# A change to a kernel

A Trainium2 kernel in Tile. Each change is traced through the code before it is run; then its result is given, and at the end why.

## The inputs

From the reference program:

~~~python
D_MODEL = 1024
BATCH = 1
SEQ = 256
DEPTH = 2
N_EVEN = (DEPTH + 1) // 2
N_ODD = DEPTH // 2
NORM_EPS = 1e-6
F32 = jnp.float32
GLA_HEADS = 4
GLA_DK = D_MODEL // 16
GLA_DV = D_MODEL // 8
GLA_RANK = 16
GLA_TAU = 16.0
GLA_CHUNK = 64
GLA_SIZES = (GLA_HEADS * GLA_DK, GLA_HEADS * GLA_DK, GLA_HEADS * GLA_DV, GLA_HEADS * GLA_DV, GLA_RANK)
GLA_COLS = 2 * GLA_HEADS * GLA_DK + 2 * GLA_HEADS * GLA_DV + GLA_RANK
RWKV_HEADS = 8
RWKV_N = 64
RWKV_WIDTH = RWKV_HEADS * RWKV_N
RWKV_LORA_W = 64
RWKV_LORA_A = 64
RWKV_LORA_G = 128
RWKV_CHUNK = 16
RWKV_DECAY_SCALE = 0.6065306597126334
RWKV_GN_EPS = RWKV_N * 1e-5
RWKV_L2_EPS = 1e-12
RWKV_SIZES = (RWKV_WIDTH, RWKV_LORA_W, RWKV_WIDTH, RWKV_WIDTH, RWKV_LORA_A, RWKV_LORA_G)
RWKV_COLS = 3 * RWKV_WIDTH + RWKV_LORA_W + RWKV_LORA_A + RWKV_LORA_G
AB_COLS = GLA_COLS + RWKV_COLS
LRU_WIDTH = D_MODEL // 2
LRU_BLOCKS = 4
LRU_BLOCK = LRU_WIDTH // LRU_BLOCKS
LRU_C = 8.0
LRU_CONV = 4
MLSTM_HEADS = 4
MLSTM_CONV = 4
def setup_inputs(seed=0):
    out = dict(first_inputs(seed))
    for name, value in second_inputs(seed + 1).items():
        if name != "x":
            out[name + "_2"] = value
    return out
def setup_inputs(seed=0):
    import zlib
    import numpy as np
    out = dict(_drawn_inputs(seed))
    spreads = {}
    factors = {'mem_norm_g': 4.593,
     'rwkv_k_k': 8.0,
     'rwkv_ln_g': 2.947,
     'lru_gate_b': 8.0,
     'mlstm_norm_g': 3.288,
     'norm_xattn_g': 5.324,
     'hgrn_lb_2': 3.476,
     'hgrn_norm_w_2': 3.215,
     'g_post_ffn_2': 3.926,
     'b_gu_2': 8.0,
     'b_down_2': 8.0}
    for name, (base, spread) in spreads.items():
        noise = np.random.default_rng([zlib.crc32(name.encode()), seed]).standard_normal(out[name].shape)
        drawn = base * np.exp(spread * noise) if base else spread * noise
        out[name] = jnp.asarray(drawn.astype(out[name].dtype))
    for name, factor in factors.items():
        out[name] = (out[name] * factor).astype(out[name].dtype)
    return out
~~~

## The kernel

This version passes the check below. Parts that the changes do not touch are left out, as marked.

~~~python
import math
from contextlib import ExitStack
import numpy as np
import concourse.bass as bass
import concourse.tile as tile
from concourse import mybir
F32 = mybir.dt.float32
F32R = mybir.dt.float32r
BF16 = mybir.dt.bfloat16
I32 = mybir.dt.int32
AF = mybir.ActivationFunctionType
OP = mybir.AluOpType
# ... lines 13 to 29 left out
SPL = 2
GA, GN = 2, 2
WARM = {
    "lt1": 4,
    "lg1": 14,
    "y": 14,
}
LAG = 2
MJ = 3
RK, BP = (0, 5)
RINGB = 6
KVB = 8
BLKB = 24
ORDER = (("small", 4), ("lp", 1), ("cp", 1), ("hlp", 3), ("hbp", 10), ("rawp", 5))
RKN = [(1, 0), (1, 2)]
SGB, SLB = 2, 2
WH = 1
KQ = 2
XR = "sv"
HP = {}
LRUP = "034"
MO = 0
TO = 0
# ... lines 53 to 58 stand in the diff
PRE = (0, 0, 2, 2, 3, 3)
D = 1024
T = 256
DFF = 2752
NFB = 22
NE = 32
RW = 1552
EPS = 1e-6
NEG = -1e30
def _cols(v):
    v = np.asarray(v).reshape(-1)
    n = -(-v.size // 128)
    out = np.zeros((n * 128,), v.dtype)
    out[: v.size] = v
    return out.reshape(n, 128).T
def _pvec(I):
    mu = I["rwkv_mu"][0]
    parts = []
    def add(name, arr):
        parts.append((name, arr))
    for l in range(2):
        add(f"g_mix{l}", _cols(I["norm_mix_g"][l]))
        add(f"g_xa{l}", _cols(I["norm_xattn_g"][l]))
# ... lines 82 to 165 left out
def _consts0():
# ... lines 167 to 169 left out
    return _pack([
        ("ident", (p == q).astype(f)),
# ... lines 172 to 182 left out
    q = np.arange(96) % 32
    cap = np.where(q < 2, 64, np.where(q < 17, 96, 32))
    row = lambda a: np.broadcast_to(a[None, :], (128, 96)).astype(f)
    return _pack([
        ("rid", row(q)),
        ("off", row(cap + 64 * (np.arange(96) // 32))),
        ("iota16", np.broadcast_to(np.arange(16)[None, :], (128, 16)).astype(f)),
    ])
def _pack(parts):
    off, o = {}, 0
    for n, a in parts:
        off[n] = (o, a.shape[1])
        o += a.shape[1]
    return np.ascontiguousarray(np.concatenate([a for _, a in parts], 1)), off
class Net:
    def __init__(self, tc, ctx, dr, offs):
        self.tc, self.ctx, self.dr, self.nc = tc, ctx, dr, tc.nc
        self.offs = offs
        self.queue, self.loads, self.after, self.ahead = {}, [], None, None
        self.nada = 0
        nc = self.nc
        ec = ctx.enter_context
# ... lines 205 to 211 stand in the diff
        self.half = self.kp.tile([128, 16], F32, name="mhalf")
        nc.gpsimd.memset(self.half, -0.5)
        self.h = self.load_rows(self.dr["x"][0], "h", keep=True)
        self.c0 = self.kp.tile([128, self.dr["consts0"].shape[1]], F32, name="c0")
        nc.sync.dma_start(self.c0, self.dr["consts0"])
        self.ident = self.C0("ident")
        self.ones = self.C0("ones")
    def C0(self, name):
        o, w = self.offs["consts0"][name]
        return self.c0[:, o:o + w]
    def router_w(self):
        nc = self.nc
        self.wr = self.lp.tile([128, 8, NE], F32, name="wr")
        nc.sync.dma_start(self.wr, self.dr["w_router_2"][0].rearrange("(k p) e -> p k e", p=128))
        self.br = self.lp.tile([128, NE], F32, name="br")
        row = self.cp.tile([1, NE], F32, name="brow")
        nc.sync.dma_start(row, self.dr["b_router_2"][0:1, :])
        ps = self.ps("rb")
        for k in range(8):
            self.mm(ps[0:1, 0:NE], self.modc[:, 2, k:k + 1], self.wr[:, k, :], start=(k == 0), stop=(k == 7))
        nc.vector.tensor_tensor(row, ps[0:1, 0:NE], row, op=OP.add)
        ps = self.ps("rb")
# ... lines 234 to 236 left out
    def open1(self, ctx):
        tc, ec = self.tc, ctx.enter_context
        self.psum = ec(tc.tile_pool(name="psum", bufs=8, space=bass.MemoryType.PSUM))
        self.nd = 4
        for n, k in ORDER:
            setattr(self, n, ec(tc.tile_pool(name=n, bufs=k)))
# ... lines 243 to 262 left out
    def blk(self, name, dt=F32):
        self.n += 1
        return self.blkp.tile([128, 1024], dt, tag="blk", name=f"B{name}_{self.n}")
    def ps(self, name="ps"):
        self.n += 1
        dense = name in ("pj", "vps", "mk", "mvp", "qp", "ug", "tm", "ada", "as", "accd", "mc", "bc", "rb", "wm")
        return self.psum.tile([128, 512], F32, tag="pd" if dense and self.nd else "ps",
                              bufs=self.nd if dense and self.nd else 8 - self.nd, name=f"{name}_{self.n}")
# ... lines 271 to 273 left out
    def warm(self, point):
# ... lines 275 to 277 left out
        last = next(i for i in reversed(self.nc.cur_bb.bb.instructions) if i.engine == mybir.EngineType.PE)
        a = self.ident.bitcast(BF16)
        ps = self.ps("wm")
        with self.tc.issue_after(last):
# ... lines 282 to 301 left out
    def sm(self, name, w, dt=F32, bufs=None):
# ... lines 303 to 306 left out
        kw = {} if bufs is None else {"bufs": bufs}
# ... lines 308 to 310 left out
    def wunit(self, pieces, zero=None, tile=None, rows=128):
# ... lines 312 to 321 left out
        with ExitStack() as c:
            if self.after:
                self.after[0] -= 1
                if self.after[0] < 0:
                    for i in self.after[1]:
                        c.enter_context(self.tc.issue_after(i.ins))
# ... lines 328 to 372 left out
    def token_row(self, cols, name):
        ps = self.ps("tr")
        for tt in range(2):
            self.mm(ps[:, 128 * tt:128 * tt + 128], cols[tt].to_broadcast([128, 128]), self.ident)
# ... lines 377 to 401 left out
    def scaled_T(self, xr, g):
        nc = self.nc
        xh, xl = self.new_xT("x")
        for k2 in range(4):
            ps = self.ps("tr").rearrange("p (k t) -> p k t", k=2)
            for kk, tt in (((0, 0), (0, 1), (1, 0), (1, 1)), ((0, 0), (1, 0), (0, 1), (1, 1)))[TO]:
                k = 2 * k2 + kk
                nc.tensor.transpose(ps[:, kk, tt * 128:tt * 128 + 128], xr[tt][:, k * 128:k * 128 + 128], self.ident)
# ... lines 410 to 431 left out
    def mixer0(self, xT, memkv):
# ... lines 433 to 505 left out
        c2 = -0.5 * 0.6065306597126334
        nc.vector.tensor_scalar(lw, lw, c2, c2, op0=OP.mult, op1=OP.add)
# ... lines 508 to 566 left out
        def to_tm(src, dst, eng):
            for tt in range(2):
                ps = self.ps("tt")
                for j in range(4):
                    nc.tensor.transpose(ps[:, j * 128:j * 128 + 128], src(j, tt), self.ident)
# ... lines 572 to 594 left out
        AB = [self.sm("AB", 512, bufs=2) for _ in range(2)]
# ... lines 596 to 632 left out
        tmp = self.sm("rwt", 64, bufs=2)
# ... lines 634 to 642 left out
        for dst, pat in ((X, "p l j -> p j l"), (XT, "p l j -> p l j")):
            B = self.sm("B", 512)
# ... lines 645 to 654 left out
        Y = [self.sm("Y", 512, bufs=2) for _ in range(2)]
# ... lines 656 to 659 left out
                py = h8(self.ps("py"))
# ... lines 661 to 723 left out
            py = h8(self.ps("py"))
# ... lines 725 to 755 left out
        for j2 in range(2):
            ps = self.ps("yt").rearrange("p (k t) -> p k t", k=2)
            for jj in range(2):
                j = 2 * j2 + jj
                for tt in range(2):
                    nc.tensor.transpose(ps[:, jj, ts(tt)], yn[tt][:, j * 128:j * 128 + 128], self.ident)
# ... lines 762 to 775 left out
    def gla_tiles(self):
        self.n += 1
        return [self.fb(n) for n in ("qk", "sg", "V")] + [self.small.tile([128, 256], F32, tag="alr", bufs=1, name=f"alr_{self.n}")]
# ... lines 779 to 809 left out
    def gla(self, tiles, al2, mh, ml):
# ... lines 811 to 848 left out
        for tt in range(2):
            for j in range(2):
                nc.tensor.transpose(ps[:, (2 * tt + j) * 128:(2 * tt + j) * 128 + 128], b2(kef)[:, j, tt * 128:tt * 128 + 128], self.ident)
# ... lines 852 to 866 left out
        S = [None] + [self.sm("gS", 256, bufs=3).rearrange("p (b e) -> p b e", b=2) for _ in range(3)]
# ... lines 868 to 878 left out
        on = [q4(self.sm("gon", 512)) for _ in range(2)]
# ... lines 880 to 894 left out
        for j2 in range(2):
            ps = b2(self.ps("gt"))
            for jj in range(2):
                j = 2 * j2 + jj
                for tt in range(2):
                    nc.tensor.transpose(ps[:, jj, tt * 128:tt * 128 + 128], on[j % 2][:, j // 2, tt, :], self.ident)
# ... lines 901 to 936 left out
    def xattn(self, h, l, kv):
# ... lines 938 to 952 left out
        for h2 in range(2):
# ... lines 954 to 960 left out
            for hh in range(2):
                hd = 2 * h2 + hh
                pt = self.ps("pt").rearrange("p (k t) -> p k t", k=2)
                for kt in range(2):
                    for tt in range(2):
                        nc.tensor.transpose(pt[:, kt, tt * 128:tt * 128 + 128], P[tt][:, hd, kt * 128:kt * 128 + 128], self.ident)
                PT = self.sm("PT", 512).rearrange("p (k t) -> p k t", k=2)
                nc.vector.tensor_copy(PT, pt)
# ... lines 969 to 988 left out
    def ffn(self, h, l, aside=None):
# ... lines 990 to 993 left out
        Wu, Wd = self.dr["ffn_w_up"][l], self.dr["ffn_w_down"][l]
# ... lines 995 to 1019 left out
        def down_unit(j):
            n = min(128, DFF - 128 * j)
            return self.wunit([(lambda r: r[0:n], Wd[128 * j:128 * j + n, :])], rows=n)
# ... lines 1023 to 1027 left out
        held, acts = [], {}
        for n in range(NFB + LAG):
            if n < NFB:
                acts[JO[n]] = up(JO[n])
            if aside and n == MJ:
                aside()
            if n >= LAG:
                i = JO[n - LAG]
                unit = down_unit(i)
                if n - LAG < NFB - TAIL:
                    for tt in range(2):
                        down(i, acts[i], unit, tt)
                else:
                    held.append((i, acts[i], unit))
# ... lines 1042 to 1045 left out
    def mixer1(self, xT):
# ... lines 1047 to 1126 left out
        for tt in range(2):
            nc.tensor.transpose(pq[:, tt, :], qn[:, tt * 128:tt * 128 + 128], self.ident)
# ... lines 1129 to 1131 left out
        nc.vector.tensor_tensor(dg, ch[:, 5, :].unsqueeze(2).to_broadcast([4, 4, 4]),
                                self.ident[0:4, 0:4].unsqueeze(1).to_broadcast([4, 4, 4]), op=OP.mult)
# ... lines 1134 to 1143 left out
        for j2 in range(2):
            pq_, pk_ = b2(self.ps("q_")), b2(self.ps("k_"))
            pe = b2(self.ps("se"))
            for jj in range(2):
# ... lines 1148 to 1150 left out
                self.mm(pe[:, jj, :], self.ident[0:4, j:j + 1].to_broadcast([4, 128]), fx)
# ... lines 1152 to 1176 left out
        for j in range(4):
            self.mm(pr_[j // 2][:, j % 2, :], self.ident[0:4, j:j + 1].to_broadcast([4, 128]), tmp)
# ... lines 1179 to 1229 left out
        for j2 in range(2):
            ps = b2(self.ps("ht"))
            for jj in range(2):
                j = 2 * j2 + jj
                for tt in range(2):
                    nc.tensor.transpose(ps[:, jj, tt * 128:tt * 128 + 128], h4(hn[tt])[:, j, :], self.ident)
# ... lines 1236 to 1296 left out
    def row_bc(self, src, t):
        self.nc.sync.dma_start(t, bass.AP(tensor=src.tensor, offset=src.offset, ap=[[0, 128], [1, D]]))
# ... lines 1299 to 1327 left out
    def mod_cols(self, mrow, rows):
        nc = self.nc
        mc = self.modc
        for r, parts in rows:
            pc = self.ps("mc").rearrange("p (i c) -> p i c", i=4)
            for i in range(4):
                nc.tensor.transpose(pc[:, i, :], mrow[r][:, 128 * i:128 * i + 128], self.ident)
# ... lines 1335 to 1385 left out
        self.after = [GA, (i, j), GN]
        return sq, s1
    def mod_T(self, xr, sc, sh):
        nc = self.nc
        xh, xl = self.new_xT("x")
        for k2 in range(4):
            ps = self.ps("tr").rearrange("p (k t) -> p k t", k=2)
            t = self.sm("mt", 512).rearrange("p (k t) -> p k t", k=2)
            for kk in range(2):
                k = 2 * k2 + kk
                for tt in range(2):
                    nc.tensor.transpose(ps[:, kk, tt * 128:tt * 128 + 128], xr[tt][:, k * 128:k * 128 + 128], self.ident)
# ... lines 1398 to 1403 left out
        self.last = i
        return xh, xl
    def flip(self, t, x):
        nc = self.nc
        for k2 in range(2):
            ps = self.ps("tr").rearrange("p (k t) -> p k t", k=4)
            for kk in range(4):
                k = 4 * k2 + kk
                nc.tensor.transpose(ps[:, kk, :], x[:, 128 * k:128 * k + 128], self.ident)
# ... lines 1413 to 1417 left out
    def mixer2(self, xT, mrow):
# ... lines 1419 to 1478 left out
        for tt in range(2):
            pa, pk = h4(self.ps("pa")), h4(self.ps("pk"))
            a, kt = h4(self.sm("aT", 512)), h4(self.sm("kt", 512))
            for j in range(4):
                self.mm(pa[:, j, :], b3(ke)[:, j, ts(tt)], b3(q)[:, j, ts(tt)])
                nc.tensor.transpose(pk[:, j, :], b3(kd)[:, j, ts(tt)], self.ident)
# ... lines 1485 to 1500 left out
        on = [self.sm("on", 512) for _ in range(2)]
# ... lines 1502 to 1525 left out
        def attend(tt, par, i0, ni):
# ... lines 1527 to 1539 left out
            pt = self.ps("apt").rearrange("p (a t) -> p a t", a=4)
            for i in range(ni):
                for kt in range(nk):
                    nc.tensor.transpose(pt[:, nk * i + kt, :], S[:, i, kt * 128:kt * 128 + 128], self.ident)
            PT = self.sm("aPT", 512).rearrange("p (a t) -> p a t", a=4)
            nc.vector.tensor_copy(PT, pt)
# ... lines 1546 to 1569 left out
        for j2 in range(2):
            ps = b2(self.ps("ot"))
            for jj in range(2):
                j = 2 * j2 + jj
                for tt in range(2):
                    nc.tensor.transpose(ps[:, jj, ts(tt)], h4(on[tt])[:, j, :], self.ident)
# ... lines 1576 to 1579 left out
        for j2 in range(2):
            ps = b2(self.ps("at"))
            for jj in range(2):
                j = 2 * j2 + jj
                for tt in range(2):
                    nc.tensor.transpose(ps[:, jj, ts(tt)], oa[tt][:, j * 128:j * 128 + 128], self.ident)
# ... lines 1586 to 1588 left out
    def preload(self, n):
        Wg = self.dr["w_gu_2"][0]
        for i in range(len(self.pre), min(len(self.pre) + n, NPRE)):
            self.pre.append(self.ring(Wg[i % 2, 128 * (i // 2):128 * (i // 2) + 128, :]))
# ... lines 1593 to 1601 left out
        held = []
# ... lines 1603 to 1614 left out
    def gated_add(self, x, y, gate):
# ... lines 1616 to 1636 left out
        self.id4 = self.small.tile([128, NE], F32, name="id4", bufs=1)
# ... lines 1638 to 1651 left out
        for tt in range(2):
# ... lines 1653 to 1657 left out
            lT = self.small.tile([128, 128], F32, tag="lT", name=f"lT{tt}", bufs=2)
# ... lines 1659 to 1663 left out
    def second_mix(self, x, normed, mrow):
# ... lines 1665 to 1668 left out
        with self.tc.issue_after(self.last.ins):
# ... lines 1670 to 1673 left out
        mT = self.mixer2(xT, mrow)
        y = self.dense_tm(self.dr["w_out_2"][0], mT, (4, 5, 6, 7, 0, 1, 2, 3), BK[3], self.fb)
        self.gated_add(x, y, self.gate_m)
    def C2(self, name):
        o, w = self.offs["consts2"][name]
        return self.ct2[:, o:o + w]
    def open2(self, ctx):
        tc, ec = self.tc, ctx.enter_context
        self.psum = ec(tc.tile_pool(name="psum2", bufs=8, space=bass.MemoryType.PSUM, reuse_waits="tile"))
        self.nd = 0
        self.mp = ec(tc.tile_pool(name="mp", bufs=1, reuse_waits="tile"))
        self.m2 = ec(tc.tile_pool(name="m2", bufs=2, reuse_waits="tile"))
        self.ringp = [ec(tc.tile_pool(name=f"ringp{i}", bufs=1, reuse_waits="tile")) for i in range(RINGB)]
        self.nring8 = 0
        nc = self.nc
        self.acc = [self.mt(f"acc{tt}", [128, D]) for tt in range(2)]
        self.xg = self.mt("xg", [128, 8, 128])
    def mt(self, name, shape, dt=F32):
        return self.mp.tile(shape, dt, name=name)
    def ya(self):
        return self.mt2("ya", [128, D], bufs=1)
    def mt2(self, name, shape, dt=F32, bufs=None):
# ... lines 1696 to 1707 stand in the diff
        for h, t in enumerate(ts):
            self.ring_half(t, src, h)
        return lambda c, n=512: ts[c // 1024][:, c % 1024:c % 1024 + n]
    def ring_half(self, t, src, h):
        if len(src.shape) == 2:
            s = src[:, 1024 * h:1024 * h + 1024]
        else:
            a = src.shape[1] // 2
            s, t = src[:, a * h:a * h + a, :], t.rearrange("p (a c) -> p a c", a=a)
        self.last_ring = self.nc.sync.dma_start(t, s)
    def ring8(self, src):
# ... lines 1719 to 1724 stand in the diff
            tile = self.ring_kind()
            if tile:
                ts.append([tile("ring") for _ in range(2)])
            else:
                t = self.ringt()
                ts.append([t[:, 0:1024], t[:, 1024:2048]])
        for h in range(2):
            for t, src in zip(ts, srcs):
                self.ring_half(t[h], src, h)
# ... lines 1734 to 1741 stand in the diff
        self.x = x
        self.gate = self.mt("gate", [128, 2, NE])
        mask = self.mt("mask", [128, 2, NE])
        self.posm = self.mt("posm", [128, 2, NE])
        lgs = []
        for tt in range(2):
            lg = self.lg[:, tt, :]
            mx = self.mt2("mx", [128, 8])
            nc.vector.max(mx, lg)
            gt, eq, cs = self.mt2("gw", [128, 192])[:, 0:3 * NE].rearrange("p (a e) -> a p e", a=3)
            cnt = self.mt2("cnt", [128, 1])
            nc.vector.tensor_scalar(gt, lg, mx[:, 3:4], 0.0, op0=OP.is_gt, op1=OP.add, accum_out=cnt)
            nc.vector.tensor_scalar(eq, lg, mx[:, 3:4], None, op0=OP.is_equal)
            nc.vector.tensor_tensor_scan(cs, self.ones[:, 0:NE], eq, 0.0, op0=OP.mult, op1=OP.add)
            nc.vector.tensor_scalar(cnt, cnt, -1.0, 4.0, op0=OP.mult, op1=OP.add)
            nc.vector.scalar_tensor_tensor(eq, cs, cnt, eq, op0=OP.is_le, op1=OP.mult)
            nc.vector.tensor_tensor(mask[:, tt, :], gt, eq, op=OP.add)
            lgs.append((lg, mx))
        ones, before = self.ones, self.C0("before")
        for tt in range(2):
            pp = self.ps("pp")
            if tt == 1:
# ... lines 1764 to 1792 left out
    def later(self):
        c = ExitStack()
        for i in self.mark + [self.last_ring]:
            c.enter_context(self.tc.issue_after(i.ins))
        return c
    def bias_parts(self):
# ... lines 1799 to 1801 left out
        for hf in range(2):
# ... lines 1803 to 1806 left out
            t = self.mt2("sg", [128, 512], bufs=SGB).bitcast(BF16)
# ... lines 1808 to 1826 left out
    def transposed(self, a):
        pg = self.ps("gT")
        for tt in range(2):
            self.nc.tensor.transpose(pg[0:NE, tt * 128:tt * 128 + 128], a[:, tt, :], self.ident)
# ... lines 1831 to 1841 left out
        pr, pc = self.ps("cr"), self.ps("cc")
        for tt in range(2):
            self.mm(pr[r, 0:NE], self.ones[:, r], mask[:, tt, :], start=(tt == 0), stop=(tt == 1))
            counted = self.mm(pc[r, 0:1], m3[:, tt, :], self.ones[:, 0:1], start=(tt == 0), stop=(tt == 1))
        nc.vector.tensor_copy(self.cnt, pc[r, 0:1])
        kr, kc, rk = self.mt("kr", [96, NE]), self.mt("kc", [96, 1]), self.mt("rkc", [96, 1])
        nc.vector.scalar_tensor_tensor(kr, pr[r, 0:NE], 32.0, self.C0("tie_r")[r], op0=OP.mult, op1=OP.add)
        nc.vector.scalar_tensor_tensor(kc, self.cnt, 32.0, self.C0("tie_c")[r], op0=OP.mult, op1=OP.add)
        nc.vector.tensor_scalar(kr, kr, kc, 0.0, op0=OP.is_gt, op1=OP.add, accum_out=rk)
        self.perm = self.mt("perm", [96, NE])
        nc.vector.tensor_scalar(self.perm, self.C0("iota")[r, 0:NE], rk, None, op0=OP.is_equal)
        self.sel3p = self.mt("sel3p", [128, NE], BF16)
        nc.vector.tensor_copy(self.sel3p[r], self.perm)
        pe = self.ps("er")
        ordered = self.mm(pe[:, 0:NE], self.C0("pid32")[0:NE].to_broadcast([NE, 128]), self.perm[0:NE])
        self.erow = self.mt("erow", [128, NE])
        nc.vector.tensor_copy(self.erow, pe[:, 0:NE])
        self.eidx = self.mt("eidx", [128, NE], I32)
        return [counted, ordered, nc.vector.tensor_copy(self.eidx, self.erow)]
    def permute(self, gT):
        self.gatep, self.posp = self.mt("gatep", [128, 2, NE]), self.mt("posp", [128, 2, NE])
        for t, dst in ((gT, self.gatep), (self.transposed(self.posm), self.posp)):
            for tt in range(2):
# ... lines 1865 to 1871 stand in the diff
        xg, pre = self.xg, self.pre
        def selection(pos, es, caps):
            offs = (0, caps[0])
            Dm = self.mt2("sl", [128, 512], bufs=SLB)[:, 0:256].rearrange("p (t s) -> p t s", t=2)
            for tt in range(2):
                for i in range(2):
                    nc.vector.tensor_scalar(Dm[:, tt, offs[i]:offs[i] + caps[i]], slot[:, 0:caps[i]], pos[:, tt, es[i]:es[i] + 1],
                                            self.rs[:, tt:tt + 1], op0=OP.is_equal, op1=OP.mult)
            return Dm
        def dispatch(Dm, first=False):
            nb = 4 if first else 2
            w = 8 // nb
            dps = [self.ps("dx").rearrange("p (k t) -> p k t", k=4) for _ in range(nb)]
            for db, tt in [(db, tt) for tt in range(2) for db in range(8)] if first else [(db, tt) for db in range(8) for tt in range(2)]:
                self.mm(dps[db // w][:, db % w, :], self.x[tt][:, db * 128:db * 128 + 128], Dm[:, tt, :],
                        start=(tt == 0 and (not first or db % w == 0)), stop=(tt == 1))
                if db % w == w - 1 and tt == 1:
                    self.modulate(xg, dps[db // w], db // w, w)
        pending = None
        for pair in range(NE // 2):
            first, last = pair == 0, pair == NE // 2 - 1
            if first:
                gate, pos = self.gate, self.posm
                es, caps = (0, 1), (64, 64)
                parts = ((0, 64, 0), (64, 64, 1))
                e = es
            else:
                gate, pos = self.gatep, self.posp
                es, caps = (1 + pair, NE - pair), (96, 32)
                parts = ((0, 32, 0), (32, 32, 0), (64, 32, 0), (96, 32, 1))
                with self.tc.issue_after(self.last_ring.ins):
                    e = [nc.values_load(self.eidx[0:1, q:q + 1], engines=(mybir.EngineType.SP,), min_val=0, max_val=NE - 1) for q in es]
            offs = (0, caps[0])
            if last:
                self.gate_row()
            def wg(i, k):
                if first:
                    return Wg[e[i], 128 * k:128 * k + 128, :]
# ... lines 1910 to 1921 stand in the diff
            for k in range(8):
                with ExitStack() as c:
                    if first:
                        c.enter_context(self.tc.issue_after(self.loads[-1].ins))
                        if k == 0:
                            c.enter_context(self.tc.high_priority(offset=0))
                    w = [pre.pop(0) if pre else self.ring(wg(i, k)) for i in range(2)]
                for n in range(4):
                    for o, m, i in parts:
                        with ExitStack() as c:
                            for r, kn in enumerate(RKN):
                                if first and (k, n) >= kn:
                                    c.enter_context(self.tc.issue_after(ranked[r].ins))
                            self.mm(pg[n][o:o + m], xg[:, k, o:o + m], w[i](512 * n), start=(k == 0), stop=False)
                if k == CB and pending:
                    pending()
                if first and k == RK:
                    with self.later():
                        ranked = self.rank()
                if first and k == BP:
                    with self.later(), self.tc.issue_after(ranked[2].ins):
# ... lines 1943 to 1948 stand in the diff
                    biased = self.mm(pg[n][o:o + m], sel[0:96, es[i]:es[i] + 1].to_broadcast([96, m]),
                                     self.b3[0:96, 512 * n:512 * n + 512], start=False)
            pgt = self.ps("gw")
            for tt in range(2):
                gw = self.mt2("gw", [128, 192])[:, 0:128]
                for i in range(2):
                    q = slice(es[i], es[i] + 1)
                    with self.later():
                        nc.vector.tensor_scalar(gw[:, offs[i]:offs[i] + caps[i]], slot[:, 0:caps[i]], pos[:, tt, q], gate[:, tt, q], op0=OP.is_equal, op1=OP.mult)
                with self.tc.issue_after(biased.ins):
                    nc.tensor.transpose(pgt[:, tt * 128:tt * 128 + 128], gw, self.ident)
            if last:
                GT = self.mt2("GT", [128, T])
                nc.scalar.copy(GT, pgt[:, 0:T])
                self.pa = [self.ps("cb")[:, 0:256] for _ in range(2)]
                for tt in range(2):
                    self.mm(self.pa[tt], self.ident, self.acc[tt][:, 768:1024], stop=False)
                self.warm("last")
            else:
                GT, gs = self.mt2("GT", [128, T], F32R), self.mt2("gs", [128, 1])
                nc.vector.tensor_scalar(GT, pgt[:, 0:T], 0.0, None, op0=OP.is_gt)
                nc.scalar.activation(self.mt2("gw", [128, 192]).bitcast(BF16)[:, 0:T], pgt[:, 0:T], AF.Identity, accum_out=gs)
                with self.later():
                    Dm = selection(self.posp, (2 + pair, NE - 1 - pair), (96, 32))
            acts = [self.swiglu(pg[n], pg[n + 2]) for n in range(2)]
            if not last:
                with self.tc.issue_after(biased.ins):
                    dispatch(Dm)
            aT = self.ya().rearrange("p (k s) -> p k s", k=8)
# ... lines 1978 to 1984 stand in the diff
                self.last_down(ws, aT, parts, GT)
                break
            pd = [self.ps("dn") for _ in range(2)]
            ws = [[self.ring(wd(i, u)) for i in range(2)] for u in range(4)]
            for u, w in enumerate(ws):
                for a in range(2):
                    k = 2 * u + a
                    for n in range(2):
                        for o, m, i in parts:
                            c0 = a * 1024 + 512 * n
                            self.mm(pd[n][o:o + m], aT[:, k, o:o + m], w[i](c0), start=(k == 0), stop=(k == 7))
            if pair == 6:
                self.overflow_table()
            elif pair == 8:
                self.overflow_slots()
            yh, yl = self.mt2("ya", [128, D], F32R, bufs=1), []
            for n in range(2):
                h, t = yh[:, 512 * n:512 * n + 512], self.mt2("sl", [128, 512], F32R, bufs=SLB)
                nc.scalar.mul(h, pd[n], gs)
                nc.vector.scalar_tensor_tensor(t, pd[n], gs, h.bitcast(F32), op0=OP.mult, op1=OP.subtract)
                yl.append(t)
            def pending(GT=GT, yh=yh, yl=yl):
                for n in range(2):
                    s = slice(512 * n, 512 * n + 512)
                    for tt in range(2):
                        p = self.ps("cb")
                        g = GT[:, tt * 128:tt * 128 + 128]
                        self.mm(p, g, yh[:, s], stop=False)
                        self.mm(p, g, yl[n], start=False)
# ... lines 2014 to 2021 stand in the diff
            s, w = cols[u], cols[u].stop - cols[u].start
            pd = self.ps("dn")
            for k in range(8):
                for o, m, i in parts:
                    v = ws[k // 4][i](512 * (k % 4), w) if u == 0 else ws[u + 1][i](256 * k, w)
                    self.mm(pd[o:o + m, 0:w], aT[:, k, o:o + m], v, start=(k == 0), stop=(k == 7))
            nc.vector.tensor_copy(y[:, s], pd[:, 0:w])
        def combine(u):
            s, w = cols[u], cols[u].stop - cols[u].start
            pa = [self.ps("cb")[:, 0:w] for _ in range(2)] if u < 2 else self.pa
            for tt in range(2):
                self.mm(pa[tt], GT[:, tt * 128:tt * 128 + 128], y[:, s], start=(u < 2))
            for tt in range(2):
                if u < 2:
                    nc.vector.tensor_tensor(self.acc[tt][:, s], pa[tt], self.acc[tt][:, s], op=OP.add)
                self.gated(tt, u, s, self.acc[tt][:, s] if u < 2 else pa[tt])
        down(0)
        down(1)
        combine(0)
        down(2)
        combine(1)
        combine(2)
# ... lines 2044 to 2046 left out
    def gated(self, tt, u, s, a):
        junk = self.mt2("sg", [128, 512], bufs=SGB).bitcast(BF16)
        self.nc.scalar.activation(junk[:, s], a, AF.Square, accum_out=self.ss[:, tt, u:u + 1])
        self.nc.vector.tensor_tensor(self.t[tt][:, s], a, self.gate_f[:, s], op=OP.mult)
# ... lines 2051 to 2064 left out
    def swiglu(self, pglu, plin):
        nc = self.nc
        g, l = self.mt2("sg", [128, 512], bufs=SGB), self.mt2("sl", [128, 512], bufs=SLB)
# ... lines 2068 to 2072 left out
    def overflow_table(self):
# ... lines 2074 to 2080 left out
        fl, rk, e3 = self.mt2("sl", [128, 512], bufs=SLB)[0:32, 0:288].rearrange("p (x e) -> x p e", x=3)
# ... lines 2082 to 2089 left out
        oh, t2 = (self.mt2("sg", [128, 512], bufs=SGB).bitcast(BF16)[0:32, 0:768].rearrange("p (a b) -> p a b", a=8) for _ in range(2))
# ... lines 2091 to 2100 left out
        self.ovsel = sel = self.mt("ovsel", [32, 16])
        nc.vector.tensor_scalar(sel, eb[:, 2, :], self.C0("pid32")[0:32], None, op0=OP.is_equal)
        nc.vector.tensor_scalar(eb[:, 1, :], eb[:, 1, :], -1.0, None, op0=OP.mult)
        self.oveb = eb
    def overflow_slots(self):
        nc, sel, eb = self.nc, self.ovsel, self.oveb
        self.ovp = self.mt("ovp", [128, 2, 16])
        self.ovg = self.mt("ovg", [128, 2, 16])
        pTs = self.transposed(self.posp)
        for tt in range(2):
            p = self.ps("op")
            self.mm(p[:, 0:16], pTs[0:NE, tt * 128:tt * 128 + 128], sel, stop=False)
            self.mm(p[:, 0:16], self.ones[0:1, :], eb[0:1, 1, :], start=False)
            nc.scalar.copy(self.ovp[:, tt, :], p[:, 0:16])
        gTs = self.transposed(self.gatep)
        for tt in range(2):
            p = self.ps("og")
            self.mm(p[:, 0:16], gTs[0:NE, tt * 128:tt * 128 + 128], sel)
            nc.scalar.copy(self.ovg[:, tt, :], p[:, 0:16])
    def overflow(self):
        nc, tc = self.nc, self.tc
        Wg, Wd = self.dr["w_gu_2"][0], self.dr["w_down_2"][0]
# ... lines 2123 to 2128 stand in the diff
            for tt in range(2):
                nc.scalar.copy(pc[:, tt:tt + 1], self.ovp[:, tt, bass.ds(i, 1)])
                nc.scalar.copy(pc[:, 2 + tt:3 + tt], self.ovg[:, tt, bass.ds(i, 1)])
            dm = self.mt2("gw", [128, 192])[:, 0:128].rearrange("p (a s) -> p a s", a=2)
            gw = self.mt2("GT", [128, T]).rearrange("p (t a s) -> p t a s", t=2, a=2)
            for tt in range(2):
                nc.vector.tensor_scalar(dm[:, tt, :], self.C0("iota")[:, 1:65], pc[:, tt:tt + 1], self.rs[:, tt:tt + 1], op0=OP.is_equal, op1=OP.mult)
                nc.vector.tensor_scalar(gw[:, tt], self.C0("iota")[:, 1:65].unsqueeze(1).to_broadcast([128, 2, 64]),
                                        pc[:, tt:tt + 1], pc[:, 2 + tt:3 + tt], op0=OP.is_equal, op1=OP.mult)
            px = self.ps("ox").rearrange("p (k s) -> p k s", k=8)
            for k in range(8):
                for tt in range(2):
                    self.mm(px[:, k, :], self.x[tt][:, 128 * k:128 * k + 128], dm[:, tt, :], start=(tt == 0), stop=(tt == 1))
            xo = self.mt2("sl", [128, 512], bufs=SLB).rearrange("p (k s) -> p k s", k=8)
            bc = lambda n: self.modc[:, n, :].unsqueeze(2).to_broadcast([128, 8, 64])
            nc.vector.tensor_tensor(xo, px, bc(3), op=OP.mult)
            nc.vector.tensor_tensor(xo, xo, bc(2), op=OP.add)
            pg = [self.ps("og") for _ in range(2)]
            for k in range(8):
                for x in range(2):
                    for hf in range(2):
                        c0 = x * 1024 + hf * 512
                        self.mm(pg[x][64 * hf:64 * hf + 64], xo[:, k, :], wg[k](c0), start=(k == 0), stop=False)
            bsel = self.mt2("obs", [128, 2], BF16)
            ef = self.mt2("oef", [128, 1])
            pe = self.ps("oe")
            nc.scalar.copy(ef[0:1], self.ovid0[0:1, bass.ds(i, 1)])
            self.mm(pe[:, 0:2], self.ones[0:1, :], ef[0:1, 0:1].to_broadcast([1, 2]))
            nc.vector.tensor_scalar(bsel, pe[:, 0:2], self.C0("pid32"), None, op0=OP.is_equal)
            for x in range(2):
                for hf in range(2):
                    c0 = x * 1024 + hf * 512
                    self.mm(pg[x][64 * hf:64 * hf + 64], bsel[0:96, 0:1].to_broadcast([96, 64]), self.b3[0:96, c0:c0 + 512], start=False)
            act = self.swiglu(pg[0], pg[1])
            pt = self.ps("oat").rearrange("p (f s) -> p f s", f=4)
            for f in range(4):
# ... lines 2165 to 2171 stand in the diff
                    c0 = (k % 2) * 1024 + hf * 512
                    self.mm(pd[64 * hf:64 * hf + 64], aT[:, k % 4, k // 4, :], wd[k // 2](c0), start=(k == 0), stop=(k == 7))
            y = self.ya()[:, 0:512]
            nc.vector.tensor_copy(y, pd)
            pgt = self.ps("ogt")
            for tt in range(2):
                nc.tensor.transpose(pgt[:, tt * 128:tt * 128 + 128], gw[:, tt].rearrange("p a s -> p (a s)"), self.ident)
            GT = self.mt2("GT", [128, T])
            nc.scalar.copy(GT, pgt[:, 0:T])
            for tt in range(2):
                for hf in range(2):
                    s = slice(512 * hf, 512 * hf + 512)
                    p = self.ps("ocb")
                    self.mm(p, GT[64 * hf:64 * hf + 64, tt * 128:tt * 128 + 128], y[64 * hf:64 * hf + 64, :])
                    nc.vector.tensor_tensor(self.acc[tt][:, s], p, self.acc[tt][:, s], op=OP.add)
            for u, s in enumerate((slice(0, 512), slice(512, 768), slice(768, 1024))):
                for tt in range(2):
# ... lines 2189 to 2195 stand in the diff
                self.mm(p[:, 128 * k:128 * k + 128], self.modc[:, 4, 4 * u + k:4 * u + k + 1].to_broadcast([128, 128]), self.ident)
            self.nc.scalar.copy(self.gate_f[:, 512 * u:512 * u + 512], p)
def body(tc, dr, offs, out):
    with ExitStack() as ctx:
        net = Net(tc, ctx, dr, offs)
        net.keep(ctx)
        with ExitStack() as c1:
            net.open1(c1)
            h = net.h
            xT = net.norm_T(h, net.V("g_mix0"))
            def memory():
                if WH >= 1:
                    net.nc.sync.dma_start(net.ct, dr["consts"])
                mem = net.load_rows(dr["mem"][0], "mem")
                return net.norm_T(mem, net.V("g_mem"))
            if WH < 2:
                memT = memory()
            kv = [net.kv_tiles() for _ in range(2)]
            mrow = [t[:, s:s + 512] for t in (net.blk("mrow") for _ in range(2)) for s in (0, 512)]
            for r in range(4):
                net.nc.gpsimd.memset(mrow[r], float(r == 3))
            net.modc = net.kp.tile([128, 5, 8], F32, name="modc")
            net.queue = {"a": net.ada(mrow)}
            def memkv():
                m = memory() if WH >= 2 else memT
                net.queue["k0"], net.queue["k1"] = (net.mem_kv(m, l, kv[l]) for l in range(2))
            if WH < 2:
                memkv()
            for l in range(2):
                if l == 1:
                    xT = net.norm_T(h, net.V("g_mix1"))
                    net.fill("n1")
                mT = net.mixer0(xT, memkv) if l == 0 else net.mixer1(xT)
                net.residual_tm(h, dr["w_mix_out"][l], mT, (4, 5, 6, 7, 0, 1, 2, 3) if l == 0 or not MO else range(8), BK[l])
                net.xattn(h, l, kv[l])
                net.ffn(h, l, (lambda: net.mod_first(mrow)) if l else None)
            xr = net.final_norm(h)
            net.second_mix(h, xr, mrow)
        with ExitStack() as c2:
# ... lines 2235 to 2241 stand in the diff
           "w_router_2", "b_router_2", "w_gu_2", "b_gu_2", "w_down_2", "b_down_2"]
def arrange(inputs):
    I = {n: np.ascontiguousarray(a) for n, a in inputs.items()}
    arrays = {n: I[n] for n in _DIRECT}
    offs = {}
    arrays["pvec"], offs["pvec"] = _pvec(I)
    arrays["wsmall"], offs["wsmall"] = _wsmall(I)
    arrays["wsmall1"] = _wsmall1(I)
    arrays["consts"], offs["consts"] = _consts()
    arrays["consts0"], offs["consts0"] = _consts0()
    arrays["consts2"], offs["consts2"] = _consts2()
    return arrays, offs
def kernel(**inputs):
    import concourse.bacc as bacc
    from concourse.bass_utils import run_bass_kernel_spmd
    arrays, offs = arrange(inputs)
    nc = bacc.Bacc("TRN2", target_bir_lowering=False, num_devices=1, dynamic_dma_scratch_size=1024)
    dr = {n: nc.dram_tensor(f"in_{n}_dram", a.shape, mybir.dt.from_np(a.dtype), kind="ExternalInput").ap()
          for n, a in arrays.items()}
    out = nc.dram_tensor("out_0_dram", (1, T, D), F32, kind="ExternalOutput").ap()
    with tile.TileContext(nc, schedule_with_timeline_sim=True) as tc:
        body(tc, dr, offs, out[0])
    r = run_bass_kernel_spmd(nc, [{f"in_{n}_dram": a for n, a in arrays.items()}], core_ids=[0])
    return r.results[0]["out_0_dram"]
~~~

## The check

Each version is built for the chip and then run in the instruction-level simulator with its race detector on. The run must end, and the outputs must be finite and agree with the reference within bounds. A version can fail by a data race, a semaphore race, a deadlock, NaN or inf, wrong values, a read of memory that it has not written, or a refusal by the build. The simulator fills memory that was never written with NaN and refuses most reads of bytes that still belong to an earlier tile. Tile gives a tile its slot at its first write; tiles of one tag take their slots in the order in which the code first writes them, while other ready work may be reordered; a deadlock over slots is found when the kernel is built. The race detector takes semaphore waits and drains, with what follows from them, as order. Queue order serves between TensorE's matmuls and transposes, except in the row-tile case below; on another engine it does not order a compute instruction's write after an earlier compute instruction's read, whatever the distance. It also counts as data races, when nothing orders them, two engines on one PSUM bank and 32-partition quadrant, reads included; two matmuls from different row tiles of one tiling mode into one bank and quadrant; and two Pool instructions in which different Q7 cores both read or both write the same 16 partitions, the cores being counted from each operand's start partition. A wait on an engine's compute instruction covers its earlier compute instructions. Most reads of SBUF or PSUM bytes last written under another tensor's name are refused, padding included.

## Change 1, to the kernel above

~~~diff
--- before.py
+++ after.py
@@ -53,6 +53,7 @@
 GP = 1
 CB = 1
 RORD = (2, 1, 5, 4, 3, 0)
+QORD = tuple(range(12))
 SEQ = "k" * 1 + "b" * 12 + "r" * 5 + "k" * 3 + "r" * 1
 JO = list(range(15))+[21]+list(range(15,21))
 NPRE = 13
@@ -205,7 +206,9 @@
         self.n = 0
     def keep(self, ctx):
         self.kp = ctx.enter_context(self.tc.tile_pool(name="keepp", bufs=1))
-        self.blkp = ctx.enter_context(self.tc.tile_pool(name="blkp", bufs=BLKB, reuse_waits="tile"))
+        self.blkc = ExitStack()
+        self.blkp = self.blkc.enter_context(self.tc.tile_pool(name="blkp", bufs=BLKB, side="right", reuse_waits="tile"))
+        self.ringq = None
         self.kvp = ctx.enter_context(self.tc.tile_pool(name="kvp", bufs=KVB, reuse_waits="tile"))
         self.nring, self.pre = 0, []
         nc = self.nc
@@ -1696,12 +1699,18 @@
         self.n += 1
         kw = {} if bufs is None else {"bufs": bufs}
         return self.m2.tile(shape, dt, tag=name, name=f"{name}_{self.n}", **kw)
+    def widen(self, ctx):
+        self.blkc.close()
+        self.ringq = [ctx.enter_context(self.tc.tile_pool(name=f"ringq{i}", bufs=1, side="right", reuse_waits="tile")) for i in range(BLKB // 2)]
+        self.nringq = 0
     def ring(self, src):
         tile = self.ring_kind()
         return self.ring44(src, tile) if tile else self.ring8(src)
     def ring_kind(self):
         kind = SEQ[self.nring % len(SEQ)]
         self.nring += 1
+        if kind == "b" and self.ringq:
+            return None
         return {"r": None, "b": self.blk, "k": self.fb}[kind]
     def ring44(self, src, tile):
         ts = [tile("ring") for _ in range(2)]
@@ -1719,6 +1728,12 @@
         t = self.ringt()
         self.last_ring = self.nc.sync.dma_start(t if len(src.shape) == 2 else t.rearrange("p (a c) -> p a c", a=src.shape[1]), src)
         return lambda c, n=512: t[:, c:c + n]
+    def spare(self):
+        p = self.ringq[QORD[self.nringq % len(QORD)]]
+        self.nringq += 1
+        self.n += 1
+        t = p.tile([128, 2048], F32, tag="ring", name=f"spare_{self.n}")
+        return t[:, 0:1024], t[:, 1024:2048]
     def ring_pair(self, srcs):
         ts = []
         for _ in srcs:
@@ -1734,8 +1749,12 @@
         return [lambda c, n=512, t=t: t[c // 1024][:, c % 1024:c % 1024 + n] for t in ts]
     def ringt(self):
         self.n += 1
-        p = self.ringp[RORD[self.nring8 % RINGB]]
-        self.nring8 += 1
+        if SEQ[(self.nring - 1) % len(SEQ)] == "b":
+            p = self.ringq[QORD[self.nringq % len(QORD)]]
+            self.nringq += 1
+        else:
+            p = self.ringp[RORD[self.nring8 % RINGB]]
+            self.nring8 += 1
         return p.tile([128, 2048], F32, tag="ring", name=f"ring_{self.n}")
     def route(self, x):
         nc = self.nc
@@ -1865,7 +1884,7 @@
                 p = self.ps("pm")
                 self.mm(p[:, 0:NE], t[0:NE, tt * 128:tt * 128 + 128], self.perm[0:NE])
                 self.nc.scalar.copy(dst[:, tt, :], p[:, 0:NE])
-    def moe(self):
+    def moe(self, rings):
         nc = self.nc
         slot = self.C0("iota")[:, 1:97]
         Wg, Wd = self.dr["w_gu_2"][0], self.dr["w_down_2"][0]
@@ -1910,12 +1929,12 @@
                 return Wg[bass.ds(e[i], 1), 128 * k:128 * k + 128, :].rearrange("a p c -> (a p) c")
             def wd(i, u):
                 if first:
-                    return Wd[e[i], 256 * u:256 * u + 256, :].rearrange("(a p) c -> p a c", p=128)
+                    return Wd[e[i], 256 * u:256 * u + 256, :].rearrange("(p a) c -> p a c", p=128)
                 if last and u < 2:
                     return Wd[bass.ds(e[i], 1), 512 * u:512 * u + 512, 0:512].rearrange("b (a p) c -> p (b a) c", p=128)
                 if last:
                     return Wd[bass.ds(e[i], 1), :, 256 * u:256 * u + 256].rearrange("b (a p) c -> p (b a) c", p=128)
-                return Wd[bass.ds(e[i], 1), 256 * u:256 * u + 256, :].rearrange("b (a p) c -> p (b a) c", p=128)
+                return Wd[bass.ds(e[i], 1), 256 * u:256 * u + 256, :].rearrange("b (p a) c -> p (b a) c", p=128)
             if first:
                 dispatch(selection(pos, es, caps), True)
             pg = [self.ps("gu") for _ in range(4)]
@@ -1943,6 +1962,8 @@
                         self.gates()
                         self.bias_parts()
                         self.permute(self.start_acc())
+            if first:
+                self.widen(rings)
             sel = self.sel3 if first else self.sel3p
             for n in range(4):
                 for o, m, i in parts:
@@ -1978,7 +1999,8 @@
             for n in range(2):
                 pt = self.ps("at").rearrange("p (f s) -> p f s", f=4)
                 for f in range(4):
-                    nc.tensor.transpose(pt[:, f, :], acts[n][:, 128 * f:128 * f + 128], self.ident)
+                    a = acts[n][:, 128 * f:128 * f + 128] if last else acts[n].rearrange("p (u q a) -> p u a q", u=2, a=2)[:, f // 2, f % 2, :]
+                    nc.tensor.transpose(pt[:, f, :], a, self.ident)
                 nc.scalar.mul(aT[:, 4 * n:4 * n + 4, :], pt, 1.0 / 1.702)
             if last:
                 ws = [self.ring_pair([wd(i, u) for i in range(2)]) for u in range(4)]
@@ -2014,8 +2036,8 @@
                         nc.vector.tensor_tensor(self.acc[tt][:, s], p, self.acc[tt][:, s], op=OP.add)
     def last_down(self, ws, aT, parts, GT):
         nc = self.nc
-        y = self.blk("y")
-        self.t = [self.xg.rearrange("p k s -> p (k s)"), self.blk("t")]
+        y, t = self.spare()
+        self.t = [self.xg.rearrange("p k s -> p (k s)"), t]
         self.ss = self.mt("fss", [128, 2, 3])
         cols = (slice(0, 512), slice(512, 768), slice(768, 1024))
         def down(u):
@@ -2123,6 +2145,7 @@
         n = nc.values_load(self.cidx[0:1, 16:17], min_val=0, max_val=15)
         with tc.For_i(0, n, 1) as i:
             e = nc.values_load(self.cidx[0:1, bass.ds(i, 1)], engines=(mybir.EngineType.SP,), min_val=0, max_val=NE - 1)
+            self.nring = SEQ.index("r") + 1
             w44 = lambda s: self.ring44(s, self.fb)
             wg = [(self.ring8 if k < 4 else w44)(Wg[bass.ds(e, 1), 128 * k:128 * k + 128, :].rearrange("a p c -> (a p) c")) for k in range(8)]
             pc = self.mt2("opc", [128, 4])
@@ -2165,7 +2188,8 @@
                 nc.tensor.transpose(pt[:, f, :], act[:, 128 * f:128 * f + 128], self.ident)
             aT = self.ya()[:, 0:512].rearrange("p (f h s) -> p f h s", f=4, h=2)
             nc.scalar.mul(aT.rearrange("p f h s -> p f (h s)"), pt, 1.0 / 1.702)
-            wd = [self.ring44(Wd[bass.ds(e, 1), 256 * u:256 * u + 256, :].rearrange("b (a p) c -> p (b a) c", p=128), self.blk) for u in range(4)]
+            self.nring = SEQ.index("b") + 1
+            wd = [self.ring8(Wd[bass.ds(e, 1), 256 * u:256 * u + 256, :].rearrange("b (a p) c -> p (b a) c", p=128)) for u in range(4)]
             pd = self.ps("od")
             for k in range(8):
                 for hf in range(2):
@@ -2189,7 +2213,7 @@
                     self.gated(tt, u, s, self.acc[tt][:, s])
             self.result()
     def gate_row(self):
-        self.gate_f = self.blk("gate_f")
+        self.gate_f = self.spare()[0]
         for u in range(2):
             p = self.ps("gf")
             for k in range(4):
@@ -2235,7 +2259,7 @@
             net.out = out
             net.open2(c2)
             net.route(h)
-            net.moe()
+            net.moe(c2)
             net.overflow()
 _DIRECT = ["x", "mem", "ab_w_in", "cd_w_in", "w_mix_out", "xattn_wq", "xattn_wkv", "xattn_wo", "ffn_w_up", "ffn_w_down",
            "final_norm_g", "w_ada_2", "b_ada_2", "g_post_mix_2", "w_in_2", "w_out_2", "g_pre_ffn_2", "g_post_ffn_2",
~~~

### Trace

1. The diff, hunk by hunk.
 - `QORD = tuple(range(12))` is a new index order.
 - `keep`: the pool `blkp` (24 slots of 4 KiB) moves to `side="right"` under its own ExitStack `blkc`, and `self.ringq = None`.
 - `widen`: closes `blkc`, opens 12 pools `ringq0..11` with `bufs=1`, one tag "ring", and sets `nringq = 0`.
 - `ring_kind`: kind "b" returns None once `ringq` exists.
 - `spare`: takes the next `ringq` slot as a [128, 2048] tile and returns its halves.
 - `ringt`: kind "b" goes to `ringq`, otherwise to `ringp`.
 - `moe(rings)`: `wd` for the ordinary pairs changes from "(a p)" to "(p a)"; `widen` runs in pair 0 after the gate/up loop; the transposes of `acts` read a stepped view except in the last pair.
 - `last_down`: `y, t = self.spare()`. `gate_row`: `self.spare()[0]`.
 - `overflow`: `nring` is forced to "r" and then "b"; `wd` uses `ring8`.
 - `body`: `net.moe(c2)`.

2. Space. 24 blocks of 1024 x 4 B = 4096 B give 98304 B per partition. 12 tiles of 2048 x 4 B = 8192 B give 98304 B too. The right side does not grow, and `blkc` is the only printed pool there, so closing it does not break the left stack's order.

3. Does `wd` still match `aT`? With "(p a)" and a = 2, row 256u + 2p + a sits on partition p, column block a. The stepped view `"p (u q a) -> p u a q"` indexed `[:, f // 2, f % 2, :]` gives element 512n + 256(f//2) + 2q + f%2 at partition q of `aT` block 4n+f. The matmul takes k = 2u + a with u = 2n + f//2 and a = f%2. First block: n=0, f=0, rows 0,2,...,254 on both sides. Middle: n=0, f=3, rows 257,259,... on both sides. Last: n=1, f=3, rows 769,771,...,1023 on both sides. These agree. The last pair keeps "(a p)" and contiguous slices; overflow does likewise. The partition still comes from dim 0 of the operand, and the free step of 2 fp32 elements is an ordinary element step.

4. Does the halving in `ring_half` fit "(p a)"? For a 3-D source, a = 2 // 2 = 1, so half h takes row block a=h into columns 1024h..1024h+1023. The consumer reads c0 = 1024a + 512n. It fits for `ring44` and `ring8` alike.

5. Which rings are of kind "b" before `widen`? `SEQ` has 1+12+5+3+1 = 22 characters; "b" is at residues 1 to 12. Preloading (at most `NPRE` = 13 rings) and the first rings loaded in pair 0's gate/up loop cover indices 0 to 12: one "k" and twelve "b", all from `blk`. Indices 13, 14, 15 are "r", finishing the 16 gate/up rings of pair 0. `ringp` only exists from `open2`, which fits a start at index 0, and `keep` sets `nring` to 0. So exactly twelve "b" rings precede `widen`. The new tiles overlay those blocks, whose readers are the pair-0 matmuls already issued in the code; Tile orders tile reuse.

6. Running `ringq` by hand. Each pair makes 16 gate/up rings and 8 down rings, 24 in all (the last pair's down rings are 4 `ring_pair` calls of 2, each calling `ring_kind` per source).
 - Pair 0: down indices 16 to 23; only 23 (residue 1) is "b", taking `ringq[0]`; `nringq` = 1.
 - Pair 1: indices 24 to 47. Residues 2 to 12 (indices 24 to 34) are 11 "b", `nringq` 1 to 11; index 45 (residue 1) starts again at slot 0. Every slot is a weight tile whose reads finish before its next use matters.
 - Before pair 15: 360 indices. 16 full cycles give 192 "b"; indices 352 to 359 have residues 0 to 7, giving 7. Total 199, less the 12 before `widen` = 187 from `ringq`.

7. Pair 15 starts with `if last: self.gate_row()`, so `self.gate_f = self.spare()[0]` takes `nringq` = 187, 187 mod 12 = 7: `gate_f` lives in `ringq7`. `nringq` becomes 188.

8. Gate/up rings of pair 15: indices 360 to 375, residues 8 to 21, 0, 1. The "b" ones are residues 8 to 12 and 1, six tiles: 188 to 193, slots 8, 9, 10, 11, 0, 1. Slot 7 is not touched yet.

9. Down rings of pair 15: indices 376 to 383, residues 2 to 9, all "b". They take 194 to 201:
 - u=0: slots 2, 3
 - u=1: slots 4, 5
 - u=2: slots 6, 7
 - u=3: slots 8, 9
 So `ring_pair` for u=2, expert i=1, is written into `ringq7`, where `gate_f` was placed. The pool has `bufs=1` and one tag, so that load has to wait for every accessor of `gate_f`.

10. When is `gate_f` done? `gated` reads `self.gate_f[:, s]` in `tensor_tensor(self.t[tt][:, s], a, self.gate_f[:, s], ...)`, called from `combine`. `combine(1)` runs on the `y` that `down(1)` writes. `down(1)` reads `ws[u + 1][i](256 * k, w)`, that is `ws[2][i]`, and `parts` contains `(96, 32, 1)`, so i=1 is read: the very tile in slot 7. Thus the load waits for `gate_f` readers, a `gate_f` reader waits for `down(1)`, and `down(1)` waits for the load. Further, `overflow` calls `gated` again after its loop, so `gate_f` lives past all of `moe`.

11. Can reordering avoid it? Tiles of one tag are first written in code order, so `gate_f`, written by `scalar.copy` in `gate_row`, precedes the down tile. The slot is fixed by `QORD[...]`, not by a free list; in the old code `gate_f` was one of 24 rotating `blk` slots, so other slots could serve. The cycle stands on every schedule.

12. The rest, briefly. `y` and `t` share tile 202, slot 10, last a gate/up tile of pair 15, so it frees. The overflow loop takes 203 to 206, slots 11, 0, 1, 2, not slot 7 or 10. Its `nring` settings make `ringt` choose `ringp` for `wg` and `ringq` for `wd`. The left-out lines, 2044 to 2046 and 2051 to 2064 among them, may contain other users of `blk`; nothing printed does so after `widen`.

13. Forecast. The layout change, the space and the overflow choice of pools hold up. The fixed rotation puts the last pair's u=2, i=1 down weights into the single slot of a still-live `gate_f`, a closed wait that does not depend on data or schedule. It should be met when the kernel is built, ahead of any simulated value.

Verdict before the run: it deadlocks (chance of passing: 4 in 100).

### Result

The version deadlocked.

~~~text
DeadlockException: Deadlock detected!
Tile ring_2238_18154 (needed by I-18156, InstDMACopy from kernel.py::1726) is waiting for a slot of tag 'ring' of pool 'ringq7' (bufs=1); all of that tag's slots are held by spare_2189_17884.
If the tiles on a line above must be live at the same time, raise bufs= for their tag or give some of them another tag.
  line 2286, in kernel: with tile.TileContext(nc, schedule_with_timeline_sim=True) as tc:
~~~

## Trying a fix

Steps 7 to 11 found it: spare_2189_17884 is gate_f in ringq7, and ring_2238_18154, needed by I-18156, is the u=2, i=1 down load. A repair must retire each spare's pool from the rotation, gate_f's and also the one holding t, which overflow reuses.

~~~diff
--- before.py
+++ after.py
@@ -1702,5 +1702,5 @@
     def widen(self, ctx):
         self.blkc.close()
-        self.ringq = [ctx.enter_context(self.tc.tile_pool(name=f"ringq{i}", bufs=1, side="right", reuse_waits="tile")) for i in range(BLKB // 2)]
+        self.ringq = [ctx.enter_context(self.tc.tile_pool(name=f"ringq{i}", bufs=1, side="right", reuse_waits="tile")) for i in QORD]
         self.nringq = 0
     def ring(self, src):
@@ -1730,6 +1730,6 @@
         return lambda c, n=512: t[:, c:c + n]
     def spare(self):
-        p = self.ringq[QORD[self.nringq % len(QORD)]]
-        self.nringq += 1
+        self.nringq %= len(self.ringq)
+        p = self.ringq.pop(self.nringq)
         self.n += 1
         t = p.tile([128, 2048], F32, tag="ring", name=f"spare_{self.n}")
@@ -1751,5 +1751,5 @@
         self.n += 1
         if SEQ[(self.nring - 1) % len(SEQ)] == "b":
-            p = self.ringq[QORD[self.nringq % len(QORD)]]
+            p = self.ringq[self.nringq % len(self.ringq)]
             self.nringq += 1
         else:
~~~

After gate_f retires ringq7, eleven pools rotate: gate/up takes 8 to 11, 0, 1; down takes 2 to 6 and 8 to 10; y and t retire 11; overflow takes 0 to 3. Every tile displaced is a weight whose readers come earlier, and the byte total is unchanged. The main risk is a fault that the deadlock hid, in a left-out line or in the new rows and stepped transposes. Chance of passing: 86 in 100.

The patched version passed the check.

The run confirms that retiring `gate_f`'s pool clears the stop and that no second fault was hidden; the patched version was not run on a chip. The patch cures the fault and gives up two rotating pools. "Must retire each spare's pool" is too strong: with only `gate_f`'s retired, overflow's loads take slots 0 to 3 and miss `t` in 11, so that part is unproven. The pool count now follows `QORD`, no longer `BLKB`; a changed `BLKB` needs both.

## Why change 1 failed

The deciding rule, from the code and the message: a pool with `bufs=1` and one tag gives its slot to the next tile only after the earlier tile's accessors, and a fixed index cannot turn to a free pool instead. Before the change `gate_f` held one of the 24 slots of a single tag in `blkp`, so a later block could take another slot while `gate_f` stayed live.

On a chip. The build stops while the instructions are being ordered, so no program exists and nothing reaches a chip.

The trace in hindsight. Steps 7 to 11 decided it: the count, the slot of `gate_f`, the u=2, i=1 load in that slot, and the reader behind `down(1)`. The forecast rests on them. One statement in step 10 is false: by its indentation the `gated` call of `overflow` stands inside the `tc.For_i` body, after the `wd` loads of each pass, and not after the loop. That `gate_f` lives past all of `moe` still follows. Step 5 took the start index from partly omitted code; the slot number in the message agrees with its count of twelve "b" rings before `widen`. Its words "all from `blk`" can hold only for the twelve "b" rings, since `ring_kind` sends the "k" ring to `self.fb`; the count of "b" rings does not change. Step 12's slots 11, 0, 1, 2 for overflow hold for the failing version; in the patched version they are 0 to 3, again clear of `gate_f` and `t`. Its doubt about unseen users of `blk` is met by the patched version, which kept the closed `blkc` and passed. It also kept the space, the "(p a)" rows and the stepped transposes, so the pass bears out steps 2 to 4 for the check.

To carry over. When a long-lived tile moves from a pool with many slots into a fixed rotation of one-slot pools, count the rotation index at its allocation and at every later one until its last reader, loops after the main one included.
